# A change to a kernel

A Trainium2 kernel in Tile. Each change is traced through the code before it is run; then its result is given, and at the end why.

## The inputs

From the reference program:

~~~python
D_MODEL = 1024
BATCH = 1
SEQ = 1024
DEPTH = 1
SSD_D_INNER = 1024
SSD_HEAD_DIM = 64
SSD_HEADS = SSD_D_INNER // SSD_HEAD_DIM
SSD_GROUPS = 2
SSD_D_STATE = 128
SSD_CONV = 4
SSD_CHUNK = 128
SSD_CONV_DIM = SSD_D_INNER + 2 * SSD_GROUPS * SSD_D_STATE
SSD_NORM_EPS = 1e-5
DA_HEADS = 8
DA_HEAD_DIM = 64
DA_WIDTH = DA_HEADS * 2 * DA_HEAD_DIM
ROPE_THETA = 500000.0
ROPE_DIM = DA_HEAD_DIM // 4
Q_BLOCK = 128
SUBLN_EPS = 1e-5
D_FF = 2816
FFN_CONV = 3
N_BRANCH = 2
NORM_EPS = 1e-6
IN_SPLITS = (
    SSD_D_INNER,
    SSD_D_INNER + SSD_CONV_DIM,
    SSD_D_INNER + SSD_CONV_DIM + SSD_HEADS,
    SSD_D_INNER + SSD_CONV_DIM + SSD_HEADS + DA_WIDTH,
    SSD_D_INNER + SSD_CONV_DIM + SSD_HEADS + 2 * DA_WIDTH,
    SSD_D_INNER + SSD_CONV_DIM + SSD_HEADS + 3 * DA_WIDTH,
)
IN_WIDTH = SSD_D_INNER + SSD_CONV_DIM + SSD_HEADS + 3 * DA_WIDTH + N_BRANCH * D_MODEL
kernel_name = 'hybrid_ssd_diffattn_gated_convffn'
~~~

The reference program's inputs, by name, type and shape:

~~~text
x: float32 [1, 1024, 1024]
c: float32 [1, 1024]
w_ada: float32 [1, 1024, 6144]
b_ada: float32 [1, 6144]
pre_norm1_w: float32 [1, 1024]
w_in: float32 [1, 1024, 7696]
conv_ssd_w: float32 [1, 4, 1536]
conv_ssd_b: float32 [1, 1536]
dt_bias: float32 [1, 16]
a_log: float32 [1, 16]
d_skip: float32 [1, 16]
ssd_norm_w: float32 [1, 1024]
w_ssd_o: float32 [1, 1024, 1024]
lambda_q1: float32 [1, 64]
lambda_k1: float32 [1, 64]
lambda_q2: float32 [1, 64]
lambda_k2: float32 [1, 64]
subln_w: float32 [1, 128]
w_attn_o: float32 [1, 1024, 1024]
w_out: float32 [1, 1024, 1024]
post_norm1_w: float32 [1, 1024]
pre_norm2_w: float32 [1, 1024]
w_up: float32 [1, 1024, 5632]
conv_ffn_w: float32 [1, 3, 5632]
conv_ffn_b: float32 [1, 5632]
w_down: float32 [1, 2816, 1024]
post_norm2_w: float32 [1, 1024]
~~~

## The kernel

This version passes the check below. Parts that the changes do not touch are left out, as marked.

~~~python
import math
from contextlib import ExitStack
import numpy as np
import concourse.bass as bass
import concourse.tile as tile
from concourse import mybir
from concourse._compat import with_exitstack
F32 = mybir.dt.float32
F32R = mybir.dt.float32r
AF = mybir.ActivationFunctionType
ALU = mybir.AluOpType
AX = mybir.AxisListType
P = 128
D = 1024
S = 1024
HALF = 512
KD = D // P
NH = 16
NFF = 22
# ... lines 20 to 22 left out
V_B1S, V_B1C, V_PN1, V_CW, V_CB, V_SN, V_SUB, V_FW, V_FB = 0, 8, 16, 24, 72, 84, 92, 93, 225
NVEC = 269
R_DTB, R_AL, R_DS, R_LAM = 0, 16, 32, 48
NROW = 48 + 256
class Slots:
# ... lines 28 to 31 left out
    def get(self, name, dtype=F32, shape=(P, D)):
        k = self.free_list.pop(0)
        t = self.pool.tile(list(shape), dtype, tag=f"s{k}", name=name, bufs=1)
        self.of[id(t)] = (k, t)
        return t
    def put(self, *tiles):
        for t in tiles:
            k, _ = self.of.pop(id(t))
            self.free_list.append(k)
@with_exitstack
def kernel_body(ctx: ExitStack, tc: tile.TileContext, a: dict, out: bass.AP, dbg=None):
    nc = tc.nc
    V, A, G, T, SP = nc.vector, nc.scalar, nc.gpsimd, nc.tensor, nc.sync
    cp = ctx.enter_context(tc.tile_pool(name="cp", bufs=1))
    wp = ctx.enter_context(tc.tile_pool(name="wp", bufs=1))
    sp = ctx.enter_context(tc.tile_pool(name="sp", bufs=1))
    pp = ctx.enter_context(tc.tile_pool(name="pp", bufs=1, space=bass.MemoryType.PSUM))
    dp = ctx.enter_context(tc.tile_pool(name="dp", bufs=1, space=bass.MemoryType.DRAM))
    SL = Slots(sp, NSLOT)
    def const(name, shape, dtype=F32):
        return cp.tile(shape, dtype, tag=name, name=name)
    def ps_mm(name):
        return pp.tile([P, 2, HALF], F32, tag="mm", name=name, bufs=2)
    def ps_wa(name):
        return pp.tile([P, HALF], F32, tag="wa", name=name, bufs=2)
    def ps_wb(name):
        return pp.tile([P, HALF], F32, tag="wb", name=name, bufs=1)
    def ps_wc(name):
        return pp.tile([P, HALF], F32, tag="wc", name=name, bufs=1)
    def split(hi, lo, raw):
        A.activation(hi, raw, AF.Copy)
        V.tensor_tensor(lo, raw, hi.bitcast(F32), op=ALU.subtract)
    def load_block(ap, name):
        raw = wp.tile([P, KD, P], F32, tag="wraw", name=f"{name}_raw", bufs=3)
        SP.dma_start(raw.rearrange("p k c -> p (k c)"), ap)
        hi = wp.tile([P, KD, P], F32R, tag="whi", name=f"{name}_hi", bufs=4)
        lo = wp.tile([P, KD, P], F32R, tag="wlo", name=f"{name}_lo", bufs=4)
        split(hi, lo, raw)
        return hi, lo
    def load_moving(src, k0, nk, c0, w, name):
        raw = wp.tile([P, nk, w], F32, tag="wraw", name=f"{name}_raw", bufs=3)
        SP.dma_start(raw, src[k0 * P : (k0 + nk) * P, c0 : c0 + w].rearrange("(k p) c -> p k c", p=P))
        hi = wp.tile([P, nk, w], F32R, tag="whi", name=f"{name}_hi", bufs=4)
        lo = wp.tile([P, nk, w], F32R, tag="wlo", name=f"{name}_lo", bufs=4)
        split(hi, lo, raw)
        return hi, lo
    def mm3(ps, pairs):
        n = len(pairs)
        for i, ((lh, ll), (rh, rl)) in enumerate(pairs):
            T.matmul(ps, lh, rh, start=(i == 0), stop=False)
            T.matmul(ps, lh, rl, start=False, stop=False)
            T.matmul(ps, ll, rh, start=False, stop=(i == n - 1))
    def block_half(ps, w, x, half):
        mm3(ps, [((w[0][:, k, :], w[1][:, k, :]), (x[k][half][:, 0, :], x[k][half][:, 1, :])) for k in range(KD)])
    def new_hl(name):
        return SL.get(name, F32R, (P, 2, HALF))
# ... lines 88 to 99 stand in the diff
    SP.dma_start(tri, a["tri"])
    maskneg = const("maskneg", [P, P])
    SP.dma_start(maskneg, a["maskneg"])
    selr = const("selr", [32, NH])
# ... lines 104 to 179 stand in the diff
        A.activation(u, pf, AF.Identity, scale=cw[:, 3:4], bias=vec[:, V_CB + b : V_CB + b + 1])
        for d in (1, 2, 3):
            V.scalar_tensor_tensor(u[:, d:], pf[:, : S - d], cw[:, 3 - d : 4 - d], u[:, d:], op0=ALU.mult, op1=ALU.add)
        o = SL.get(f"xbcT{b}")
        A.activation(o, u, AF.Silu)
        xbcT.append(o)
    SL.put(*cu)
    xsT, BT, CT = xbcT[:8], xbcT[8:10], xbcT[10:12]
# ... lines 188 to 213 stand in the diff
        for i in range(8):
            ps = ps_mm(f"z{c0}_{i}")[:, 0, :wdt]
            half, q = divmod(i, 4)
            tsl = slice(q * P, (q + 1) * P)
            mm3(ps, [((hT[k][half][:, 0, tsl], hT[k][half][:, 1, tsl]), (wz[k // 2][0][:, k % 2, :], wz[k // 2][1][:, k % 2, :])) for k in range(KD)])
            lo = 0
            if c0 == 0:
                lo = NH
                V.tensor_tensor(dtr[:, i, :], ps[:, :NH], rows[:, R_DTB : R_DTB + NH], op=ALU.add)
# ... lines 223 to 229 left out
    CH = 8 * NH
# ... lines 231 to 237 left out
    V.tensor_scalar(t1, t0, 2.0, None, op0=ALU.add)
    V.reciprocal(t1, t1)
    V.tensor_tensor(t0, t0, t1, op=ALU.mult)
    V.tensor_tensor(t1, t0, t0, op=ALU.mult)
    dtf = f(dt)
    V.tensor_scalar(dtf, t1, 2.0 / 15, 2.0 / 13, op0=ALU.mult, op1=ALU.add)
    for m in (11, 9, 7, 5, 3, 1):
        V.tensor_tensor(dtf, dtf, t1, op=ALU.mult)
        V.tensor_scalar(dtf, dtf, 2.0 / m, None, op0=ALU.add)
    V.tensor_tensor(dtf, dtf, t0, op=ALU.mult)
    V.scalar_tensor_tensor(dtf, x_, 0.0, dtf, op0=ALU.max, op1=ALU.add)
    A.activation(aexp, rows[:, R_AL : R_AL + NH], AF.Exp)
    V.scalar_tensor_tensor(la, dt, -1.0, aexp[:, None, :].broadcast_to([P, 8, NH]), op0=ALU.mult, op1=ALU.mult)
    pa = ps_wa("acum_ps")
# ... lines 252 to 257 stand in the diff
    A.activation(f(dte), f(dte), AF.Exp)
    hi_r = hi_t
    V.tensor_copy(hi_r, acum)
    V.tensor_copy(acx[:, :, :NH], hi_r.bitcast(F32))
    V.tensor_tensor(acx[:, :, NH:], acum, hi_r.bitcast(F32), op=ALU.subtract)
    acT = SL.get("acT", F32R, (P, S))
    for half in range(2):
        pt = ps_wa(f"acT_ps{half}")
        for q in range(4):
            T.transpose(pt[:32, q * P : (q + 1) * P], acx[:, 4 * half + q, :], ident)
        V.tensor_copy(acT[:32, half * HALF : (half + 1) * HALF], pt[:32, :])
    SL.put(hi_t)
    dump("dt", dtf)
    dump("acum", f(acum))
    GW = HALF
    RH = NH // 2
# ... lines 274 to 279 stand in the diff
    zt = SL.get("zt")
    ssy = const("ssy", [P, 8, 2])
    v3 = lambda t: t.rearrange("p (h d) -> p h d", d=64)
    bc64 = lambda t: t[:, :, None].broadcast_to([P, RH, 64])
    for c in range(8):
        tok = slice(c * P, (c + 1) * P)
        y = yt[c % 2]
        SP.dma_start(zt, zd[c])
        for g in range(2):
            hs = slice(g * RH, (g + 1) * RH)
            gs = slice(g * GW, (g + 1) * GW)
# ... lines 291 to 298 stand in the diff
            T.matmul(pc[:, :P], BT[g][:, tok], CT[g][:, tok], start=True, stop=True)
            T.transpose(pc[:, P : 2 * P], BT[g][:, tok], ident)
            V.tensor_tensor(cbm[:, g, :], pc[:, :P], tri, op=ALU.mult)
            A.copy(btok[:, g, :], pc[:, P : 2 * P])
            for b4 in range(2):
                pb = ps_wa(f"pb{c}_{g}_{b4}")
                for r in range(4):
                    h = g * RH + 4 * b4 + r
# ... lines 307 to 316 stand in the diff
            V.tensor_tensor(y[:, gs], py, y[:, gs], op=ALU.add)
            pn, po = prev[c % 2], prev[(c + 1) % 2]
            if c > 0:
                pq = ps_wc(f"po{c}_{g}")
                T.matmul(pq, CT[g][:, tok], po[:, g, :], start=True, stop=True)
                V.tensor_tensor(v3(tt[:, gs]), v3(pq), bc64(ea[:, c, hs]), op=ALU.mult)
                G.tensor_tensor(y[:, gs], y[:, gs], tt[:, gs], op=ALU.add)
            if c < 7:
                pst = ps_wc(f"pst{c}_{g}")
                T.matmul(pst, btok[:, g, :], xdd[:, gs], start=True, stop=True)
                if c > 0:
                    G.tensor_tensor(v3(pn[:, g, :]), v3(po[:, g, :]), bc64(cd[:, c, hs]), op=ALU.mult)
                    V.tensor_tensor(pn[:, g, :], pst, pn[:, g, :], op=ALU.add)
                else:
                    A.copy(pn[:, g, :], pst)
        V.tensor_tensor(y, y, zt, op=ALU.mult)
        for g in range(2):
            A.activation(tt[:, g * GW : (g + 1) * GW], y[:, g * GW : (g + 1) * GW], AF.Square, accum_out=ssy[:, c, g : g + 1])
        rstd_of(ssy[:, c, :], ssy[:, c, :], 1.0 / (4 * GW), 1e-5)
# ... lines 336 to 342 stand in the diff
            ps = ps_mm(f"v{vh}_{i}")[:, 0, :]
# ... lines 344 to 363 stand in the diff
        for q in range(4):
            SP.dma_start(yr[q], yd[4 * half + q])
        for k in range(KD):
            ps = ps_wa(f"ytr{k}_{half}")
            for q in range(4):
                T.transpose(ps[:, q * P : (q + 1) * P], yr[q][:, k * P : (k + 1) * P], ident)
            nw = vec[:, V_SN + k : V_SN + k + 1]
# ... lines 371 to 378 stand in the diff
        w = load_block(a["w_ssd_o"][j], f"wso{j}")
        ps = ps_mm(f"so{j}")
        SP.dma_start(gth, gsd[j])
        for half in range(2):
            block_half(ps[:, half, :], w, yT, half)
# ... lines 384 to 404 stand in the diff
    lams = const("lams", [P, 2])
    nlam = const("nlam", [P, 1])
    rl = rows[:, R_LAM : R_LAM + 256].rearrange("p (a b d) -> p a b d", a=2, b=2)
    V.tensor_tensor(lamt, rl[:, :, 0, :], rl[:, :, 1, :], op=ALU.mult)
    V.reduce_sum(lams, lamt, axis=AX.X)
    A.activation(lams, lams, AF.Exp)
    V.tensor_tensor(nlam, lams[:, 1:2], lams[:, 0:1], op=ALU.subtract)
# ... lines 412 to 425 stand in the diff
    aTs = [SL.get(f"aT{i}", F32, (P, 2, 4, P)) for i in range(1)]
    osb = SL.get("osb", F32, (P, 2, 4, P))
# ... lines 428 to 433 stand in the diff
                ps = ps_wa(f"{wn}p{j}_{half}")
                block_half(ps, w, hT, half)
                A.activation(qf[:, half * HALF : (half + 1) * HALF], ps, AF.Copy, scale=0.125 if t == 0 else 1.0)
            V.stream_shuffle(sw, qf, perm)
# ... lines 438 to 444 stand in the diff
    coef = const("coef", [P, 2])
# ... lines 446 to 452 stand in the diff
                i = 4 * grp + qi
                L = (i + 1) * P
                bq = i % 2
                tsl = slice(i * P, (i + 1) * P)
                pr = pt_[bq]
                for s in range(2):
                    rsl = slice(64 * s, 64 * s + 64)
# ... lines 460 to 466 stand in the diff
                V.reciprocal(rsm[:, qi, :], ssum[:, bq, :])
                V.scalar_tensor_tensor(coef[:, bq : bq + 1], ssum[:, bq, 0:1], nlam, rsm[:, qi, 1:2], op0=ALU.mult, op1=ALU.mult)
                V.scalar_tensor_tensor(pr[0][:, :L], pr[1][:, :L], coef[:, bq : bq + 1], pr[0][:, :L], op0=ALU.mult, op1=ALU.add)
                for k0 in range(0, i + 1, 4):
                    nk = min(4, i + 1 - k0)
                    ptr = ps_wb(f"at{j}_{i}_{k0}")
                    at = aTs[0][:, (k0 // 4 + i) % 2]
                    for k in range(nk):
                        T.transpose(ptr[:, k * P : (k + 1) * P], pr[0][:, (k0 + k) * P : (k0 + k + 1) * P], ident)
# ... lines 476 to 482 stand in the diff
            V.tensor_tensor(sqt, rsm[:, :, 0], rsm[:, :, 0], op=ALU.mult)
            V.tensor_tensor(sqt, sqt, sso, op=ALU.mult)
            rstd_of(sqt, sqt, 1.0 / P, 1e-5)
            V.tensor_tensor(sqt, sqt, rsm[:, :, 0], op=ALU.mult)
            V.tensor_tensor(ob, po, sqt[:, :, None].broadcast_to([P, 4, P]), op=ALU.mult)
            ptr = ps_wb(f"ot{j}_{grp}")
            for qi in range(4):
                T.transpose(ptr[:, qi * P : (qi + 1) * P], ob[:, qi, :], ident)
            oe = osb[:, 1].rearrange("p q d -> p (q d)")
            A.activation(oe, ptr, AF.Copy, scale=subw)
            SP.dma_start(atd[j][:, grp * HALF : (grp + 1) * HALF], oe)
    def gate_att(j):
        w = load_block(a["w_gate"][8 + j], f"wga{j}")
        for half in range(2):
            ps = ps_wa(f"ga{j}_{half}")
            block_half(ps, w, hT, half)
# ... lines 499 to 510 stand in the diff
        for j in range(8):
            SP.dma_start(dbg["att"][j], atd[j])
    if dbg is not None and "ms" in dbg:
        for j in range(8):
            SP.dma_start(dbg["ms"][j], msd[j])
    oT = [[new_hl(f"oT{k}_{h}") for h in range(2)] for k in range(KD)]
    stg = [SL.get(f"stg{i}") for i in range(2)]
    for half in range(2):
# ... lines 519 to 522 left out
    mT = [[new_hl(f"mT{k}_{h}") for h in range(2)] for k in range(KD)]
    gth = SL.get("gth2")
    mst = SL.get("mst")
    mt = SL.get("mt")
    for j in range(8):
        w = load_block(a["w_attn_o"][j], f"wao{j}")
        ps = ps_mm(f"ao{j}")
        SP.dma_start(gth, gad[j])
        SP.dma_start(mst, msd[j])
        for half in range(2):
            block_half(ps[:, half, :], w, oT, half)
            hsl = slice(half * HALF, (half + 1) * HALF)
            V.scalar_tensor_tensor(mt[:, hsl], gth[:, hsl], 1.0, ps[:, half, :], op0=ALU.add, op1=ALU.mult)
            V.tensor_tensor(mt[:, hsl], mt[:, hsl], mst[:, hsl], op=ALU.add)
            split(mT[j][half][:, 0, :], mT[j][half][:, 1, :], mt[:, hsl])
# ... lines 538 to 550 stand in the diff
    rsm2 = const("rsm2", [P, 8])
    for half in range(2):
# ... lines 553 to 594 stand in the diff
                T.transpose(ps[:, q * P : (q + 1) * P], xr[q][:, k * P : (k + 1) * P], ident)
            A.copy(h2T[k][half][:, 0, :], ps)
# ... lines 597 to 603 stand in the diff
    for fb in range(NFF):
        g_ = ug[fb % 2]
        v_ = uv[0]
        for u, b in ((g_, fb), (v_, NFF + fb)):
            w = load_block(a["w_up"][b], f"wu{b}")
            ps = ps_mm(f"up{b}")
            for half in range(2):
                block_half(ps[:, half, :], w, h2T, half)
            pf = ps.rearrange("p h t -> p (h t)")
# ... lines 613 to 615 left out
                V.scalar_tensor_tensor(u[:, d:], pf[:, : S - d], fw[:, 2 - d : 3 - d], u[:, d:], op0=ALU.mult, op1=ALU.add)
        A.activation(g_, g_, AF.Gelu_apprx_tanh)
        V.tensor_tensor(g_, g_, v_, op=ALU.mult)
        gT[fb] = new_hl(f"gT{fb}")
        split(gT[fb][:, 0, :], gT[fb][:, 1, :], g_[:, :HALF])
        SP.dma_start(gd[fb], g_[:, HALF:])
    SL.put(*ug, *uv)
    for k in range(KD):
# ... lines 624 to 632 stand in the diff
    for half in range(2):
        if half == 1:
            old = gT
            gT = [None] * NFF
            for fb in range(NFF):
                SL.put(old[fb])
            for fb in range(NFF):
                gT[fb] = new_hl(f"gU{fb}")
                st = gst[:, fb % 2, :]
                SP.dma_start(st, gd[fb])
                split(gT[fb][:, 0, :], gT[fb][:, 1, :], st)
        for ch in range(2):
            if ch == 0:
                acs = [ps_wa(f"fx{half}_0"), ps_wa(f"fx{half}_1"), ps_wb(f"fx{half}_2"), ps_wc(f"fx{half}_3")]
# ... lines 647 to 677 stand in the diff
        w.reshape(8, 128, -1, 128).transpose(2, 1, 0, 3).reshape(w.shape[1] // 128, 128, 1024)
    )
    cols = lambda v: v.reshape(-1, 128).T
    w_in = f("w_in")
    z, xbc, dtc, q, k, v, gates = np.split(w_in, [1024, 2560, 2576, 3600, 4624, 5648], axis=1)
    b_ada = f("b_ada")
    taps = lambda w: w.reshape(w.shape[0], -1, 128).transpose(2, 1, 0).reshape(128, -1)
    vec = np.concatenate(
        [cols(b_ada[:1024]), cols(b_ada[1024:2048]), cols(f("pre_norm1_w")), taps(f("conv_ssd_w")), cols(f("conv_ssd_b")),
         cols(f("ssd_norm_w")), cols(f("subln_w")), taps(f("conv_ffn_w")), cols(f("conv_ffn_b"))], axis=1)
    rows = np.concatenate([f("dt_bias"), f("a_log"), f("d_skip"), f("lambda_q1"), f("lambda_k1"), f("lambda_q2"), f("lambda_k2")])[None]
    norms = np.stack([f("post_norm1_w"), f("pre_norm2_w"), f("pre_norm2_w"), f("post_norm2_w")])
# ... lines 690 to 693 left out
    ropc = np.ones((128, 1024), np.float32)
    rops = np.zeros((128, 1024), np.float32)
# ... lines 696 to 737 left out
~~~

## The check

Each version is built for the chip and then run in the instruction-level simulator with its race detector on. The run must end, and the outputs must be finite and agree with the reference within bounds. A version can fail by a data race, a semaphore race, a deadlock, NaN or inf, wrong values, a read of memory that it has not written, or a refusal by the build. The simulator fills memory that was never written with NaN and refuses most reads of bytes that still belong to an earlier tile. Tile gives a tile its slot at its first write; tiles of one tag take their slots in the order in which the code first writes them, while other ready work may be reordered; a deadlock over slots is found when the kernel is built.

## Change 1, to the kernel above

~~~diff
--- before.py
+++ after.py
@@ -88,12 +88,96 @@
     def dump(name, ap):
         if dbg is not None and name in dbg:
             SP.dma_start(dbg[name], ap)
+    cT = const("cT", [P, KD])
+    SP.dma_start(cT, a["cT"])
     ident = const("ident", [P, P])
     SP.dma_start(ident, a["ident"])
-    cT = const("cT", [P, KD])
-    SP.dma_start(cT, a["cT"])
     vec = const("vec", [P, NVEC])
     SP.dma_start(vec, a["vec"])
+    ones = const("ones", [P, P])
+    V.memset(ones, 1.0)
+    nhalf = const("nhalf", [P, 8])
+    V.memset(nhalf, -0.5)
+    def rstd_of(dst, ss, mean_scale, eps):
+        V.tensor_scalar(dst, ss, mean_scale, eps, op0=ALU.mult, op1=ALU.add)
+        G.tensor_tensor(dst, dst, nhalf[:, : dst.shape[-1]], op=ALU.pow)
+    scl = const("scl", [P, KD])
+    A.activation(scl, cT, AF.Silu)
+    xhT = [SL.get(f"xhT{k}") for k in range(KD)]
+    hT = [[new_hl(f"hT{k}_{h}") for h in range(2)] for k in range(KD)]
+    ss1 = const("ss1", [P, 8])
+    rs1 = const("rs1", [P, 8])
+    xts = [SL.get(f"xt{i}") for i in range(8)]
+    junk = SL.get("junk0")
+    adat = [SL.get(f"adat{i}", F32, (P, 4, 2, P)) for i in range(4)]
+    acc0 = [SL.get(f"acc0_{i}", F32, (P, 2, P)) for i in range(2)]
+    vev = SL.get("vev", F32, (P, 2, HALF))
+    sh1 = const("sh1", [P, KD])
+    a1 = const("a1", [P, KD])
+    def load_x(half):
+        for q in range(4):
+            i = 4 * half + q
+            SP.dma_start(xts[i], a["x"][i * P : (i + 1) * P, :])
+    def norm_x(half):
+        for q in range(4):
+            i = 4 * half + q
+            A.activation(junk, xts[i], AF.Square, accum_out=ss1[:, i : i + 1])
+        hs = slice(4 * half, 4 * half + 4)
+        rstd_of(rs1[:, hs], ss1[:, hs], 1.0 / D, 1e-6)
+        for q in range(4):
+            i = 4 * half + q
+            V.tensor_scalar(xts[i], xts[i], rs1[:, i : i + 1], None, op0=ALU.mult)
+    def load_mod(j):
+        for b in range(2):
+            for g in range(2):
+                SP.dma_start(
+                    adat[(2 * j + b) % 4][:, :, g, :],
+                    a["w_ada"][b * HALF : (b + 1) * HALF, g * D + j * P : g * D + (j + 1) * P].rearrange("(k p) c -> p k c", p=P),
+                )
+    def mod(j):
+        acc = acc0[j % 2]
+        for k in range(KD):
+            wt = adat[(2 * j + k // 4) % 4][:, k % 4]
+            if k == 0:
+                V.tensor_scalar(acc, wt, scl[:, 0:1], None, op0=ALU.mult)
+            else:
+                V.scalar_tensor_tensor(acc, wt, scl[:, k : k + 1], acc, op0=ALU.mult, op1=ALU.add)
+        mp = ps_wb(f"mod{j}")
+        for g in range(2):
+            T.matmul(mp[:, 2 * g : 2 * g + 2], acc[:, g, :], ones[:, 0:2], start=True, stop=True)
+        V.tensor_tensor(sh1[:, j : j + 1], mp[:, 0:1], vec[:, V_B1S + j : V_B1S + j + 1], op=ALU.add)
+        V.tensor_tensor(a1[:, j : j + 1], mp[:, 2:3], vec[:, V_B1C + j : V_B1C + j + 1], op=ALU.add)
+        V.scalar_tensor_tensor(a1[:, j : j + 1], a1[:, j : j + 1], 1.0, vec[:, V_PN1 + j : V_PN1 + j + 1], op0=ALU.add, op1=ALU.mult)
+    def make_h(k, half):
+        ps = ps_wc(f"xtr{k}_{half}")
+        for q in range(4):
+            T.transpose(ps[:, q * P : (q + 1) * P], xts[4 * half + q][:, k * P : (k + 1) * P], ident)
+        xh = xhT[k][:, half * HALF : (half + 1) * HALF]
+        A.activation(hT[k][half][:, 0, :], ps, AF.Identity, scale=a1[:, k : k + 1], bias=sh1[:, k : k + 1])
+        V.tensor_scalar(xh, ps, a1[:, k : k + 1], sh1[:, k : k + 1], op0=ALU.mult, op1=ALU.add)
+        V.tensor_tensor(hT[k][half][:, 1, :], xh, hT[k][half][:, 0, :].bitcast(F32), op=ALU.subtract)
+    load_x(0)
+    load_mod(0)
+    norm_x(0)
+    load_x(1)
+    norm_x(1)
+    w0 = [load_block(a["w_xbc"][0], "wx0"), load_block(a["w_xbc"][1], "wx1"), load_block(a["w_gate"][0], "wgs0")]
+    px0 = [ps_mm("xbc0"), ps_mm("xbc1")]
+    pg0 = [ps_wa("gs0_0"), ps_wa("gs0_1")]
+    for k in range(KD):
+        if k + 1 < KD:
+            load_mod(k + 1)
+        mod(k)
+        for half in range(2):
+            make_h(k, half)
+            for b in range(3):
+                o = px0[b][:, half, :] if b < 2 else pg0[half]
+                wh, wl = w0[b][0][:, k, :], w0[b][1][:, k, :]
+                xh_, xl_ = hT[k][half][:, 0, :], hT[k][half][:, 1, :]
+                T.matmul(o, wh, xh_, start=(k == 0), stop=False)
+                T.matmul(o, wh, xl_, start=False, stop=False)
+                T.matmul(o, wl, xh_, start=False, stop=(k == KD - 1))
+    SL.put(junk, *adat, *acc0, *xts, *xhT)
     rows = const("rows", [P, NROW])
     SP.dma_start(rows, a["rows"].broadcast_to([P, NROW]))
     tri = const("tri", [P, P])
@@ -104,76 +188,32 @@
     SP.dma_start(selr, a["sel"])
     sel = const("sel_r", [32, NH], F32R)
     V.tensor_copy(sel, selr)
-    ones = const("ones", [P, P])
-    V.memset(ones, 1.0)
-    nhalf = const("nhalf", [P, 8])
-    V.memset(nhalf, -0.5)
-    def rstd_of(dst, ss, mean_scale, eps):
-        V.tensor_scalar(dst, ss, mean_scale, eps, op0=ALU.mult, op1=ALU.add)
-        G.tensor_tensor(dst, dst, nhalf[:, : dst.shape[-1]], op=ALU.pow)
-    scl = const("scl", [P, KD])
-    A.activation(scl, cT, AF.Silu)
-    def ada_col(g, acc):
-        for k in range(KD):
-            wt = wp.tile([P, D], F32, tag="wraw", name=f"ada{g}_{k}", bufs=3)
-            SP.dma_start(wt, a["w_ada"][k * P : (k + 1) * P, g * D : (g + 1) * D])
-            if k == 0:
-                V.tensor_scalar(acc, wt, scl[:, 0:1], None, op0=ALU.mult)
-            else:
-                V.scalar_tensor_tensor(acc, wt, scl[:, k : k + 1], acc, op0=ALU.mult, op1=ALU.add)
-    acc_sh = SL.get("acc_sh")
-    acc_sc = SL.get("acc_sc")
-    ada_col(0, acc_sh)
-    ada_col(1, acc_sc)
-    xhT = [SL.get(f"xhT{k}") for k in range(KD)]
-    hT = [[new_hl(f"hT{k}_{h}") for h in range(2)] for k in range(KD)]
-    ss1 = const("ss1", [P, 8])
-    rs1 = const("rs1", [P, 8])
-    xts = [SL.get(f"xt{i}") for i in range(4)]
-    junk = SL.get("junk0")
+    zd = [dp.tile([P, D], F32, tag=f"zd{i}", name=f"zd{i}") for i in range(8)]
+    vd = [dp.tile([P, D], F32, tag=f"vd{i}", name=f"vd{i}") for i in range(8)]
+    yd = [dp.tile([P, D], F32, tag=f"yd{i}", name=f"yd{i}") for i in range(8)]
+    gsd = [dp.tile([P, S], F32, tag=f"gsd{j}", name=f"gsd{j}") for j in range(8)]
+    gad = [dp.tile([P, S], F32, tag=f"gad{j}", name=f"gad{j}") for j in range(8)]
+    msd = [dp.tile([P, S], F32, tag=f"msd{j}", name=f"msd{j}") for j in range(8)]
+    atd = [dp.tile([P, S], F32, tag=f"atd{j}", name=f"atd{j}") for j in range(8)]
+    x1d = [dp.tile([P, D], F32, tag=f"x1d{i}", name=f"x1d{i}") for i in range(8)]
+    gd = [dp.tile([P, HALF], F32, tag=f"gd{i}", name=f"gd{i}") for i in range(NFF)]
+    rowd = [dp.tile([1, D], F32, tag=f"rowd{i}", name=f"rowd{i}") for i in range(4)]
+    def gate_out(ps, half, dst):
+        e = vev[:, half, :]
+        A.activation(e, ps, AF.Tanh, scale=0.5)
+        SP.dma_start(dst[:, half * HALF : (half + 1) * HALF], e)
     for half in range(2):
-        for q in range(4):
-            i = 4 * half + q
-            SP.dma_start(xts[q], a["x"][i * P : (i + 1) * P, :])
-            A.activation(junk, xts[q], AF.Square, accum_out=ss1[:, i : i + 1])
-        hs = slice(4 * half, 4 * half + 4)
-        rstd_of(rs1[:, hs], ss1[:, hs], 1.0 / D, 1e-6)
-        for q in range(4):
-            i = 4 * half + q
-            V.tensor_scalar(xts[q], xts[q], rs1[:, i : i + 1], None, op0=ALU.mult)
-        for k in range(KD):
-            ps = ps_wa(f"xtr{k}_{half}")
-            for q in range(4):
-                T.transpose(ps[:, q * P : (q + 1) * P], xts[q][:, k * P : (k + 1) * P], ident)
-            A.copy(xhT[k][:, half * HALF : (half + 1) * HALF], ps)
-    mp = ps_wb("modps")
-    mpv = mp.rearrange("p (a j b) -> p a j b", a=2, b=2)
-    for t, acc in enumerate((acc_sh, acc_sc)):
-        for j in range(KD):
-            T.matmul(mpv[:, t, j, :], acc[:, j * P : (j + 1) * P], ones[:, 0:2], start=True, stop=True)
-    sh1 = const("sh1", [P, KD])
-    a1 = const("a1", [P, KD])
-    V.tensor_tensor(sh1, mpv[:, 0, 0:KD, 0], vec[:, V_B1S : V_B1S + KD], op=ALU.add)
-    V.tensor_tensor(a1, mpv[:, 1, 0:KD, 0], vec[:, V_B1C : V_B1C + KD], op=ALU.add)
-    V.scalar_tensor_tensor(a1, a1, 1.0, vec[:, V_PN1 : V_PN1 + KD], op0=ALU.add, op1=ALU.mult)
-    for half in range(2):
-        for k in range(KD):
-            xs_ = xhT[k][:, half * HALF : (half + 1) * HALF]
-            A.activation(hT[k][half][:, 0, :], xs_, AF.Identity, scale=a1[:, k : k + 1], bias=sh1[:, k : k + 1])
-            V.tensor_scalar(xs_, xs_, a1[:, k : k + 1], sh1[:, k : k + 1], op0=ALU.mult, op1=ALU.add)
-            V.tensor_tensor(hT[k][half][:, 1, :], xs_, hT[k][half][:, 0, :].bitcast(F32), op=ALU.subtract)
-    SL.put(acc_sh, acc_sc, junk, *xts, *xhT)
-    if dbg is not None and "hT" in dbg:
-        for k in range(KD):
-            for h in range(2):
-                SP.dma_start(dbg["hT"][k, h], hT[k][h].bitcast(F32))
+        gate_out(pg0[half], half, gsd[0])
     cu = [SL.get(f"cu{i}") for i in range(2)]
     xbcT = []
     for b in range(12):
-        w = load_block(a["w_xbc"][b], f"wx{b}")
-        ps = ps_mm(f"xbc{b}")
-        for half in range(2):
-            block_half(ps[:, half, :], w, hT, half)
+        if b < 2:
+            ps = px0[b]
+        else:
+            w = load_block(a["w_xbc"][b], f"wx{b}")
+            ps = ps_mm(f"xbc{b}")
+            for half in range(2):
+                block_half(ps[:, half, :], w, hT, half)
         pf = ps.rearrange("p h t -> p (h t)")
         u = cu[b % 2]
         cw = vec[:, V_CW + 4 * b : V_CW + 4 * b + 4]
@@ -188,26 +228,16 @@
     if dbg is not None and "xbcT" in dbg:
         for b in range(12):
             SP.dma_start(dbg["xbcT"][b], xbcT[b])
-    zd = [dp.tile([P, D], F32, tag=f"zd{i}", name=f"zd{i}") for i in range(8)]
-    vd = [dp.tile([P, D], F32, tag=f"vd{i}", name=f"vd{i}") for i in range(8)]
-    yd = [dp.tile([P, D], F32, tag=f"yd{i}", name=f"yd{i}") for i in range(8)]
-    gsd = [dp.tile([P, S], F32, tag=f"gsd{j}", name=f"gsd{j}") for j in range(8)]
-    gad = [dp.tile([P, S], F32, tag=f"gad{j}", name=f"gad{j}") for j in range(8)]
-    msd = [dp.tile([P, S], F32, tag=f"msd{j}", name=f"msd{j}") for j in range(8)]
-    atd = [dp.tile([P, S], F32, tag=f"atd{j}", name=f"atd{j}") for j in range(8)]
-    x1d = [dp.tile([P, D], F32, tag=f"x1d{i}", name=f"x1d{i}") for i in range(8)]
-    gd = [dp.tile([P, HALF], F32, tag=f"gd{i}", name=f"gd{i}") for i in range(NFF)]
-    rowd = [dp.tile([1, D], F32, tag=f"rowd{i}", name=f"rowd{i}") for i in range(4)]
     sm1 = SL.get("sm1", F32, (P, 8, 8, NH))
     sm2 = SL.get("sm2", F32, (P, 1024))
     hi_t = SL.get("hi_t", F32R, (P, 8, NH))
     dtr, dt, la, acum, ea, cd, dte, sp0_ = (sm1[:, n] for n in range(8))
     acx = sm2[:, 0:256].rearrange("p (c h) -> p c h", c=8)
     sp1_ = sm2[:, 256:384]
+    nacum = sm2[:, 896:1024].rearrange("p (c h) -> p c h", c=8)
     cbm = sm2[:, 384:640].rearrange("p (g l) -> p g l", g=2)
     btok = sm2[:, 640:896].rearrange("p (g l) -> p g l", g=2)
     ev = [SL.get(f"ev{i}", F32, (P, 2, HALF)) for i in range(2)]
-    vev = [SL.get(f"vev{i}", F32, (P, 2, HALF)) for i in range(1)]
     n_ev = 0
     for c0, wdt in ((0, 346), (346, 346), (692, 348)):
         wz = [load_moving(a["w_zdt"], 2 * kp, 2, c0, wdt, f"wz{c0}_{kp}") for kp in range(4)]
@@ -252,6 +282,7 @@
     T.matmul(pa[:, :CH], tri, f(la), start=True, stop=True)
     T.matmul(pa[:, CH : 2 * CH], ones, f(la), start=True, stop=True)
     V.tensor_copy(f(acum), pa[:, :CH])
+    V.tensor_scalar(f(nacum), pa[:, :CH], -1.0, None, op0=ALU.mult)
     A.activation(f(ea), f(acum), AF.Exp)
     A.activation(f(cd), pa[:, CH : 2 * CH], AF.Exp)
     V.tensor_tensor(f(dte), pa[:, CH : 2 * CH], f(acum), op=ALU.subtract)
@@ -274,6 +305,7 @@
     yt = [SL.get(f"yt{i}") for i in range(2)]
     xd = SL.get("xd")
     xdd = SL.get("xdd")
+    xtk = SL.get("xtk")
     M = [SL.get(f"M{g}", F32, (P, RH, P)) for g in range(2)]
     prev = [SL.get(f"prev{i}", F32, (P, 2, GW)) for i in range(2)]
     tt = SL.get("tt")
@@ -291,8 +323,9 @@
             px = ps_wa(f"px{c}_{g}")
             for j in range(4):
                 T.transpose(px[:, j * P : (j + 1) * P], xsT[4 * g + j][:, tok], ident)
-            V.tensor_tensor(v3(y[:, gs]), v3(px), bc64(rows[:, R_DS + g * RH : R_DS + (g + 1) * RH]), op=ALU.mult)
-            V.tensor_tensor(v3(xd[:, gs]), v3(px), bc64(dt[:, c, hs]), op=ALU.mult)
+            A.copy(xtk[:, gs], px)
+            V.tensor_tensor(v3(xd[:, gs]), v3(xtk[:, gs]), bc64(dt[:, c, hs]), op=ALU.mult)
+            G.tensor_tensor(v3(y[:, gs]), v3(xtk[:, gs]), bc64(rows[:, R_DS + g * RH : R_DS + (g + 1) * RH]), op=ALU.mult)
             if c < 7:
                 G.tensor_tensor(v3(xdd[:, gs]), v3(xd[:, gs]), bc64(dte[:, c, hs]), op=ALU.mult)
             pc = ps_wa(f"pc{c}_{g}")
@@ -307,10 +340,9 @@
                     T.matmul(pb[:, r * P : (r + 1) * P], sel[:, h : h + 1].broadcast_to([32, P]), acT[:32, tok], start=True, stop=True)
                 for r in range(4):
                     h = g * RH + 4 * b4 + r
-                    V.tensor_scalar(M[g][:, 4 * b4 + r, :], pb[:, r * P : (r + 1) * P], acum[:, c, h : h + 1], 0.0, op0=ALU.subtract, op1=ALU.min)
+                    A.activation(M[g][:, 4 * b4 + r, :], pb[:, r * P : (r + 1) * P], AF.Exp, bias=nacum[:, c, h : h + 1])
                 mv = M[g][:, 4 * b4 : 4 * b4 + 4, :]
-                A.activation(mv, mv, AF.Exp)
-                V.tensor_tensor(mv, mv, cbm[:, g : g + 1, :].broadcast_to([P, 4, P]), op=ALU.mult)
+                V.scalar_tensor_tensor(mv, mv, 1.0, cbm[:, g : g + 1, :].broadcast_to([P, 4, P]), op0=ALU.min, op1=ALU.mult)
             py = ps_wb(f"py{c}_{g}")
             for r in range(RH):
                 T.matmul(py[:, r * 64 : (r + 1) * 64], M[g][:, r, :], xd[:, g * GW + r * 64 : g * GW + (r + 1) * 64], start=True, stop=True)
@@ -336,7 +368,7 @@
         for g in range(2):
             V.tensor_scalar(y[:, g * GW : (g + 1) * GW], y[:, g * GW : (g + 1) * GW], ssy[:, c, g : g + 1], 0.5, op0=ALU.mult, op1=ALU.mult)
         SP.dma_start(yd[c], y)
-    SL.put(*yt, xd, xdd, *M, *prev, tt, zt, acT, sm1, sm2, *xbcT)
+    SL.put(*yt, xd, xdd, xtk, *M, *prev, tt, zt, acT, sm1, sm2, *xbcT)
     for vh in range(2):
         wv = [load_moving(a["w_v"], 2 * kp, 2, vh * HALF, HALF, f"wv{vh}_{kp}") for kp in range(4)]
         for i in range(8):
@@ -344,20 +376,45 @@
             half, q = divmod(i, 4)
             tsl = slice(q * P, (q + 1) * P)
             mm3(ps, [((hT[k][half][:, 0, tsl], hT[k][half][:, 1, tsl]), (wv[k // 2][0][:, k % 2, :], wv[k // 2][1][:, k % 2, :])) for k in range(KD)])
-            e = vev[0][:, i % 2, :]
+            e = vev[:, i % 2, :]
             A.copy(e, ps)
             SP.dma_start(vd[i][:, vh * HALF : (vh + 1) * HALF], e)
-    def gate_block(j, wname, dst):
-        w = load_block(a["w_gate"][j], f"{wname}{j}")
-        return w
-    for j in range(8):
+    acc = SL.get("acc_r")
+    adas = [SL.get(f"adas{i}") for i in range(2)]
+    def ada_unit(u):
+        r, k = divmod(u, KD)
+        g = r + 2
+        wt = adas[u % 2]
+        SP.dma_start(wt, a["w_ada"][k * P : (k + 1) * P, g * D : (g + 1) * D])
+        if k == 0:
+            V.tensor_scalar(acc, wt, scl[:, 0:1], None, op0=ALU.mult)
+        else:
+            V.scalar_tensor_tensor(acc, wt, scl[:, k : k + 1], acc, op0=ALU.mult, op1=ALU.add)
+        if k < KD - 1:
+            return
+        brow = adas[0]
+        SP.dma_start(brow, a["b_ada"][0:1, g * D : (g + 1) * D].broadcast_to([P, D]))
+        if g != 3:
+            SP.dma_start(adas[1], a["norms"][r : r + 1, :].broadcast_to([P, D]))
+        for half in range(2):
+            pr = ps_wb(f"adar{g}_{half}")
+            hsl = slice(half * HALF, (half + 1) * HALF)
+            T.matmul(pr, ones, acc[:, hsl], start=True, stop=True)
+            V.tensor_tensor(brow[:, hsl], pr, brow[:, hsl], op=ALU.add)
+        if g != 3:
+            V.scalar_tensor_tensor(brow, brow, 1.0 if g == 4 else 0.0, adas[1], op0=ALU.add, op1=ALU.mult)
+        SP.dma_start(rowd[r], brow[0:1, :])
+    n_ada = 0
+    for j in range(1, 8):
         w = load_block(a["w_gate"][j], f"wgs{j}")
         ps = ps_mm(f"gs{j}")
         for half in range(2):
             block_half(ps[:, half, :], w, hT, half)
-            e = vev[0][:, half, :]
-            A.activation(e, ps[:, half, :], AF.Tanh, scale=0.5)
-            SP.dma_start(gsd[j][:, half * HALF : (half + 1) * HALF], e)
+            gate_out(ps[:, half, :], half, gsd[j])
+        if j >= 4:
+            for _ in range(2):
+                ada_unit(n_ada)
+                n_ada += 1
     yT = [[new_hl(f"yT{k}_{h}") for h in range(2)] for k in range(KD)]
     yr = [SL.get(f"yr{i}") for i in range(4)]
     for half in range(2):
@@ -371,8 +428,6 @@
             A.activation(yT[k][half][:, 0, :], ps, AF.Copy, scale=nw)
             V.scalar_tensor_tensor(yT[k][half][:, 1, :], ps, nw, yT[k][half][:, 0, :].bitcast(F32), op0=ALU.mult, op1=ALU.subtract)
     SL.put(*yr)
-    acc = SL.get("acc_r")
-    brow = SL.get("brow")
     gth = SL.get("gth")
     mout = SL.get("mout")
     for j in range(8):
@@ -384,21 +439,11 @@
             hsl = slice(half * HALF, (half + 1) * HALF)
             V.scalar_tensor_tensor(mout[:, hsl], gth[:, hsl], 1.0, ps[:, half, :], op0=ALU.add, op1=ALU.mult)
         SP.dma_start(msd[j], mout)
-    for r, g in enumerate((2, 3, 4, 5)):
-        ada_col(g, acc)
-        for half in range(2):
-            pr = ps_wb(f"adar{g}_{half}")
-            hsl = slice(half * HALF, (half + 1) * HALF)
-            T.matmul(pr, ones, acc[:, hsl], start=True, stop=True)
-            if half == 0:
-                SP.dma_start(brow, a["b_ada"][0:1, g * D : (g + 1) * D].broadcast_to([P, D]))
-            V.tensor_tensor(brow[:, hsl], pr, brow[:, hsl], op=ALU.add)
-        if g != 3:
-            nrm = gth
-            SP.dma_start(nrm, a["norms"][r : r + 1, :].broadcast_to([P, D]))
-            V.scalar_tensor_tensor(brow, brow, 1.0 if g == 4 else 0.0, nrm, op0=ALU.add, op1=ALU.mult)
-        SP.dma_start(rowd[r], brow[0:1, :])
-    SL.put(acc, brow, gth, mout, *vev)
+        for _ in range(3):
+            ada_unit(n_ada)
+            n_ada += 1
+    assert n_ada == 32
+    SL.put(acc, *adas, gth, mout, vev)
     for k in range(KD):
         SL.put(*yT[k])
     lamt = const("lamt", [P, 2, 64])
@@ -412,14 +457,16 @@
     V.tensor_scalar(nlam, nlam, -LAM_INIT, None, op0=ALU.add)
     subw = const("subw", [P, 1])
     V.tensor_scalar(subw, vec[:, V_SUB : V_SUB + 1], 1.0 - LAM_INIT, None, op0=ALU.mult)
-    vt = [SL.get(f"vt{i}") for i in range(8)]
-    for i in range(8):
-        SP.dma_start(vt[i], vd[i])
+    vt = [SL.get(f"vt{i}", F32, (P, 8, P)) for i in range(2)]
     ropc = SL.get("ropc")
     rops = SL.get("rops")
     SP.dma_start(ropc, a["ropc"])
     SP.dma_start(rops, a["rops"])
-    qk = [[SL.get(f"qk{s}_{t}", F32R) for t in range(4)] for s in range(2)]
+    qst = [[SL.get(f"qst{b}_{s}", F32R) for s in range(2)] for b in range(2)]
+    kst = [[SL.get(f"kst{b}_{s}", F32R) for s in range(2)] for b in range(2)]
+    klo = [SL.get(f"klo{b}", F32R) for b in range(2)]
+    thi = SL.get("thi", F32R)
+    tlo = SL.get("tlo", F32R)
     qf = SL.get("qf")
     sw = SL.get("sw")
     pt_ = [[SL.get(f"p{b}_{s}") for s in range(2)] for b in range(2)]
@@ -428,6 +475,9 @@
     gev = SL.get("gev", F32, (P, 2, HALF))
     perm = [(i + 8) % 16 if i < 16 else i for i in range(32)]
     def qk_pair(j):
+        b = j % 2
+        for kt in range(8):
+            SP.dma_start(vt[b][:, kt, :], vd[kt][:, j * P : (j + 1) * P])
         for t, wn in enumerate(("w_q", "w_k")):
             w = load_block(a[wn][j], f"{wn}{j}")
             for half in range(2):
@@ -438,7 +488,17 @@
             G.tensor_tensor(qf, qf, ropc, op=ALU.mult)
             V.tensor_tensor(sw, sw, rops, op=ALU.mult)
             V.tensor_tensor(qf, qf, sw, op=ALU.add)
-            split(qk[j % 2][2 * t], qk[j % 2][2 * t + 1], qf)
+            if t == 0:
+                split(thi, tlo, qf)
+                SP.dma_start(qst[b][0][0:64, :].bitcast(F32), thi[0:64, :].bitcast(F32))
+                SP.dma_start(qst[b][0][64:128, :].bitcast(F32), tlo[0:64, :].bitcast(F32))
+                SP.dma_start(qst[b][1][64:128, :].bitcast(F32), thi[64:128, :].bitcast(F32))
+                SP.dma_start(qst[b][1][0:64, :].bitcast(F32), tlo[64:128, :].bitcast(F32))
+            else:
+                split(thi, klo[b], qf)
+                for s in range(2):
+                    SP.dma_start(kst[b][s][0:64, :].bitcast(F32), thi[64 * s : 64 * s + 64, :].bitcast(F32))
+                    SP.dma_start(kst[b][s][64:128, :].bitcast(F32), thi[64 * s : 64 * s + 64, :].bitcast(F32))
     ssum = const("ssum", [P, 2, 2])
     nmx = const("nmx", [P, 2, 2])
     rsm = const("rsm", [P, 4, 2])
@@ -446,7 +506,7 @@
     sso = const("sso", [P, 4])
     sqt = const("sqt", [P, 4])
     def attend(j):
-        qh, ql, kh, kl = qk[j % 2]
+        qs_, ks_, kl = qst[j % 2], kst[j % 2], klo[j % 2]
         for grp in range(2):
             po = ps_wc(f"o{j}_{grp}").rearrange("p (q d) -> p q d", d=P)
             for qi in range(4):
@@ -460,7 +520,8 @@
                     sc = ps_mm(f"sc{j}_{i}_{s}").rearrange("p h t -> p (h t)")
                     for n0 in range(0, L, HALF):
                         n1 = min(L, n0 + HALF)
-                        mm3(sc[:, n0:n1], [((qh[rsl, tsl], ql[rsl, tsl]), (kh[rsl, n0:n1], kl[rsl, n0:n1]))])
+                        T.matmul(sc[:, n0:n1], qs_[s][:, tsl], ks_[s][:, n0:n1], start=True, stop=False)
+                        T.matmul(sc[:, n0:n1], qs_[s][rsl, tsl], kl[rsl, n0:n1], start=False, stop=True)
                     V.tensor_tensor(sc[:, i * P : L], sc[:, i * P : L], maskneg, op=ALU.add)
                     V.reduce_max(nmx[:, bq, s : s + 1], sc[:, :L], axis=AX.X, negate=True)
                     A.activation(pr[s][:, :L], sc[:, :L], AF.Exp, bias=nmx[:, bq, s : s + 1], accum_out=ssum[:, bq, s : s + 1])
@@ -476,7 +537,7 @@
                     A.copy(at[:, :nk].rearrange("p k q -> p (k q)"), ptr[:, : nk * P])
                     for k in range(nk):
                         kt = k0 + k
-                        T.matmul(po[:, qi, :], at[:, k, :], vt[kt][:, j * P : (j + 1) * P], start=(kt == 0), stop=(kt == i))
+                        T.matmul(po[:, qi, :], at[:, k, :], vt[j % 2][:, kt, :], start=(kt == 0), stop=(kt == i))
             ob = osb[:, 0]
             for qi in range(4):
                 A.activation(ob[:, qi, :], po[:, qi, :], AF.Square, accum_out=sso[:, qi : qi + 1])
@@ -499,12 +560,14 @@
             A.activation(gev[:, half, :], ps, AF.Tanh, scale=0.5)
             SP.dma_start(gad[j][:, half * HALF : (half + 1) * HALF], gev[:, half, :])
     qk_pair(0)
+    ga = {2: (0,), 3: (1,), 4: (2,), 5: (3,), 6: (4,), 7: (5, 6, 7)}
     for j in range(8):
         attend(j)
         if j < 7:
             qk_pair(j + 1)
-        gate_att(j)
-    SL.put(*vt, ropc, rops, *qk[0], *qk[1], qf, sw, *pt_[0], *pt_[1], *aTs, osb, gev)
+        for t in ga.get(j, ()):
+            gate_att(t)
+    SL.put(*vt, ropc, rops, *qst[0], *qst[1], *kst[0], *kst[1], *klo, thi, tlo, qf, sw, *pt_[0], *pt_[1], *aTs, osb, gev)
     for k in range(KD):
         SL.put(*hT[k])
     if dbg is not None and "att" in dbg:
@@ -538,13 +601,20 @@
     SL.put(*stg, gth, mst, mt)
     for k in range(KD):
         SL.put(*oT[k])
+    wo = [[None] * 4 for _ in range(2)]
+    for kp in range(4):
+        wo[0][kp] = load_moving(a["w_out"], 2 * kp, 2, 0, HALF, f"wo0_{kp}")
+    for kp in range(4):
+        raw = wp.tile([P, 2, HALF], F32, tag="wraw", name=f"wo1_{kp}_raw", bufs=3)
+        SP.dma_start(raw, a["w_out"][2 * kp * P : (2 * kp + 2) * P, HALF:].rearrange("(k p) c -> p k c", p=P))
+        wo[1][kp] = (new_hl(f"wo1_{kp}_hi"), new_hl(f"wo1_{kp}_lo"))
+        split(*wo[1][kp], raw)
     g1r = SL.get("g1r")
     sh2r = SL.get("sh2r")
     a2r = SL.get("a2r")
     for t, r in ((g1r, 0), (sh2r, 1), (a2r, 2)):
         SP.dma_start(t, rowd[r].broadcast_to([P, D]))
     h2T = [[None, None] for k in range(KD)]
-    mix0 = [SL.get(f"mix0_{i}", F32, (P, 2, HALF)) for i in range(2)]
     xr = [SL.get(f"xr{i}") for i in range(4)]
     tm = SL.get("tm")
     ssm = const("ssm", [P, 8, 2])
@@ -553,42 +623,25 @@
         for k in range(KD):
             h2T[k][half] = new_hl(f"h2T{k}_{half}")
         for q in range(4):
-            SP.dma_start(xr[q], a["x"][(4 * half + q) * P : (4 * half + q + 1) * P, :])
-        for ch in range(2):
-            if ch == 0:
-                acs = [ps_wa(f"mx{half}_0"), ps_wa(f"mx{half}_1"), ps_wb(f"mx{half}_2"), ps_wc(f"mx{half}_3")]
-            else:
-                mmx = [ps_mm(f"my{half}_{i}") for i in range(2)]
-                acs = [mmx[i // 2][:, i % 2, :] for i in range(4)]
-            for kp in range(4):
-                wo = load_moving(a["w_out"], 2 * kp, 2, ch * HALF, HALF, f"wo{half}_{ch}_{kp}")
-                for q in range(4):
-                    tsl = slice(q * P, (q + 1) * P)
-                    for kk in range(2):
-                        k = 2 * kp + kk
-                        m = mT[k][half]
-                        T.matmul(acs[q], m[:, 0, tsl], wo[0][:, kk, :], start=(k == 0), stop=False)
-                        T.matmul(acs[q], m[:, 0, tsl], wo[1][:, kk, :], start=False, stop=False)
-                        T.matmul(acs[q], m[:, 1, tsl], wo[0][:, kk, :], start=False, stop=(k == KD - 1))
-            for q in range(4):
-                i = 4 * half + q
-                A.activation(tm[:, :HALF], acs[q], AF.Square, accum_out=ssm[:, i, ch : ch + 1])
-                if ch == 0:
-                    A.copy(mix0[q // 2][:, q % 2, :], acs[q])
-        for q in range(4):
             i = 4 * half + q
+            tsl = slice(q * P, (q + 1) * P)
             x1 = xr[q]
+            SP.dma_start(x1, a["x"][i * P : (i + 1) * P, :])
+            ps = ps_mm(f"mix{i}")
+            for ch in range(2):
+                mm3(ps[:, ch, :], [((mT[k][half][:, 0, tsl], mT[k][half][:, 1, tsl]), (wo[ch][k // 2][0][:, k % 2, :], wo[ch][k // 2][1][:, k % 2, :])) for k in range(KD)])
+                A.activation(tm[:, ch * HALF : (ch + 1) * HALF], ps[:, ch, :], AF.Square, accum_out=ssm[:, i, ch : ch + 1])
+            pf = ps.rearrange("p h t -> p (h t)")
             V.tensor_tensor(rsm2[:, i : i + 1], ssm[:, i, 0:1], ssm[:, i, 1:2], op=ALU.add)
             rstd_of(rsm2[:, i : i + 1], rsm2[:, i : i + 1], 1.0 / (4 * D), 1e-6)
             V.tensor_scalar(rsm2[:, i : i + 1], rsm2[:, i : i + 1], 0.5, None, op0=ALU.mult)
-            V.scalar_tensor_tensor(tm[:, :HALF], mix0[q // 2][:, q % 2, :], rsm2[:, i : i + 1], g1r[:, :HALF], op0=ALU.mult, op1=ALU.mult)
-            V.scalar_tensor_tensor(tm[:, HALF:], acs[q], rsm2[:, i : i + 1], g1r[:, HALF:], op0=ALU.mult, op1=ALU.mult)
+            V.scalar_tensor_tensor(tm, pf, rsm2[:, i : i + 1], g1r, op0=ALU.mult, op1=ALU.mult)
             V.tensor_tensor(x1, x1, tm, op=ALU.add)
             SP.dma_start(x1d[i], x1)
             A.activation(tm, x1, AF.Square, accum_out=ssm[:, i, 0:1])
             rstd_of(rsm2[:, i : i + 1], ssm[:, i, 0:1], 1.0 / D, 1e-6)
             V.scalar_tensor_tensor(x1, x1, rsm2[:, i : i + 1], a2r, op0=ALU.mult, op1=ALU.mult)
-            G.tensor_tensor(x1, x1, sh2r, op=ALU.add)
+            V.tensor_tensor(x1, x1, sh2r, op=ALU.add)
         for k in range(KD):
             ps = ps_wa(f"h2tr{k}_{half}")
             for q in range(4):
@@ -597,7 +650,9 @@
             V.tensor_tensor(h2T[k][half][:, 1, :], ps, h2T[k][half][:, 0, :].bitcast(F32), op=ALU.subtract)
         for k in range(KD):
             SL.put(mT[k][half])
-    SL.put(*mix0, *xr, tm, g1r, sh2r, a2r)
+    SL.put(*xr, tm, g1r, sh2r, a2r)
+    for kp in range(4):
+        SL.put(*wo[1][kp])
     gT = [None] * NFF
     ug = [SL.get(f"ug{i}") for i in range(2)]
     uv = [SL.get(f"uv{i}") for i in range(1)]
@@ -624,9 +679,9 @@
         SL.put(*h2T[k])
     g2r = SL.get("g2r")
     SP.dma_start(g2r, rowd[3].broadcast_to([P, D]))
-    f0 = [SL.get(f"f0_{i}", F32, (P, 2, HALF)) for i in range(2)]
-    x1r = [SL.get(f"x1r{i}") for i in range(2)]
-    tf = SL.get("tf")
+    fo = [SL.get(f"fo{i}") for i in range(4)]
+    x1r = [SL.get(f"x1r{i}") for i in range(4)]
+    tf = SL.get("tf", F32, (P, HALF))
     gst = SL.get("gst", F32, (P, 2, HALF))
     ssf = const("ssf", [P, 8, 2])
     rsf = const("rsf", [P, 8])
@@ -647,31 +702,37 @@
             else:
                 mmx = [ps_mm(f"fy{half}_{i}") for i in range(2)]
                 acs = [mmx[i // 2][:, i % 2, :] for i in range(4)]
+            last = half == 1 and ch == 1
+            wd = {}
+            sched = []
             for kp in range(NFF // 2):
-                wd = load_moving(a["w_down"], 2 * kp, 2, ch * HALF, HALF, f"wd{half}_{ch}_{kp}")
-                for q in range(4):
-                    tsl = slice(q * P, (q + 1) * P)
-                    for kk in range(2):
-                        k = 2 * kp + kk
-                        T.matmul(acs[q], gT[k][:, 0, tsl], wd[0][:, kk, :], start=(k == 0), stop=False)
-                        T.matmul(acs[q], gT[k][:, 0, tsl], wd[1][:, kk, :], start=False, stop=False)
-                        T.matmul(acs[q], gT[k][:, 1, tsl], wd[0][:, kk, :], start=False, stop=(k == NFF - 1))
+                if not last or kp < NFF // 2 - 3:
+                    sched += [(kp, q) for q in range(4)]
+            if last:
+                sched += [(kp, q) for q in range(4) for kp in range(NFF // 2 - 3, NFF // 2)]
+            for kp, q in sched:
+                if kp not in wd:
+                    wd[kp] = load_moving(a["w_down"], 2 * kp, 2, ch * HALF, HALF, f"wd{half}_{ch}_{kp}")
+                tsl = slice(q * P, (q + 1) * P)
+                for kk in range(2):
+                    k = 2 * kp + kk
+                    wh, wl = wd[kp][0][:, kk, :], wd[kp][1][:, kk, :]
+                    T.matmul(acs[q], gT[k][:, 0, tsl], wh, start=(k == 0), stop=False)
+                    T.matmul(acs[q], gT[k][:, 0, tsl], wl, start=False, stop=False)
+                    T.matmul(acs[q], gT[k][:, 1, tsl], wh, start=False, stop=(k == NFF - 1))
+            csl = slice(ch * HALF, (ch + 1) * HALF)
             for q in range(4):
                 i = 4 * half + q
-                A.activation(tf[:, :HALF], acs[q], AF.Square, accum_out=ssf[:, i, ch : ch + 1])
+                A.activation(tf, acs[q], AF.Square, accum_out=ssf[:, i, ch : ch + 1])
+                V.tensor_tensor(fo[q][:, csl], acs[q], g2r[:, csl], op=ALU.mult)
                 if ch == 0:
-                    A.copy(f0[q // 2][:, q % 2, :], acs[q])
-        for q in range(4):
-            i = 4 * half + q
-            x1 = x1r[q % 2]
-            SP.dma_start(x1, x1d[i])
-            r_ = rsf[:, i : i + 1]
-            V.tensor_tensor(r_, ssf[:, i, 0:1], ssf[:, i, 1:2], op=ALU.add)
-            rstd_of(r_, r_, 1.0 / D, 1e-6)
-            V.scalar_tensor_tensor(tf[:, :HALF], f0[q // 2][:, q % 2, :], r_, g2r[:, :HALF], op0=ALU.mult, op1=ALU.mult)
-            V.scalar_tensor_tensor(tf[:, HALF:], acs[q], r_, g2r[:, HALF:], op0=ALU.mult, op1=ALU.mult)
-            V.tensor_tensor(x1, x1, tf, op=ALU.add)
-            SP.dma_start(out[i * P : (i + 1) * P, :], x1)
+                    SP.dma_start(x1r[q], x1d[i])
+                    continue
+                r_ = rsf[:, i : i + 1]
+                V.tensor_tensor(r_, ssf[:, i, 0:1], ssf[:, i, 1:2], op=ALU.add)
+                rstd_of(r_, r_, 1.0 / D, 1e-6)
+                V.scalar_tensor_tensor(fo[q], fo[q], r_, x1r[q], op0=ALU.mult, op1=ALU.add)
+                SP.dma_start(out[i * P : (i + 1) * P, :], fo[q])
 def host_arrays(i):
     f = lambda n: np.ascontiguousarray(i[n])[0]
     blocks = lambda w: np.ascontiguousarray(
~~~

### Trace

1. The diff in order.
 - Prologue: `ones`, `nhalf`, `rstd_of`, `scl` move up. `xts` grows to 8 slots; `adat` (4) and `acc0` (2) are new, and `vev` moves up. `load_mod`/`mod`/`make_h` replace `ada_col` on groups 0 and 1. `px0` takes both "mm" tiles, `pg0` both "wa", `mp` "wb", `xtr` "wc".
 - DRAM tiles move up; `gate_out` is new; xbc blocks 0 and 1 come from `px0`.
 - `nacum` is `sm2[:, 896:1024]`; `xtk` is a new slot; Exp runs before the clamp.
 - `ada_unit` spreads groups 2 to 5 over the gate and `w_ssd_o` loops.
 - Attention: `vt` per head, `qst`/`kst`/`klo`/`thi`/`tlo`, two score matmuls, gates rescheduled by `ga`.
 - `w_out`: resident `wo`, one "mm" tile per token block.
 - `w_down`: `sched`, `fo`, four `x1r`.

2. PSUM in the prologue. "mm" is 2 tiles of 2 banks, "wa" 2 banks, "wb" 1, "wc" 1: 8 banks. Could a third tile of a held tag be needed before release? The loop asks only for `ps_wb` and `ps_wc`. `pg0` is read by `gate_out` before any other `ps_wa`; `px0[0]` is read at b=0, and `xbc2` is asked for at b=2. No cycle.

3. Accumulation there. At k=0 each of six outputs starts its own bank: `px0[b][:, half, :]` is one of two banks, `pg0[half]` one. `stop` falls at k=7. `mp` holds two groups in one bank, columns 0:2 and 2:4, each one matmul with `start=True`. The Trainium skill's PSUM page says such a start clears bits over the bank, not data, so columns 0:2 survive. That closes it.

4. `adat` indices. j=0 writes tiles 0, 1; `load_mod(1)` writes 2, 3; `load_mod(2)` writes 0, 1 after `mod(0)` read them in code order; `mod(7)` reads tiles 14%4=2 and 3, written by `load_mod(7)`. `wt` is [P,2,P], as is `acc`. Column 0 of each pair feeds `sh1[:, j]`, column 2 feeds `a1[:, j]`, both before `make_h(j)`. `scl` and `vec` are written earlier, under those names.

5. Weights. `w0` holds three of four "whi"/"wlo" buffers until the k loop ends; `wx2` takes the fourth. Three `wraw` tiles are released by their splits. Fine.

6. Slots. Is there room? `NSLOT` is left out, but the old attention held hT 16, vt 8, rope 2, qk 8, qf and sw 2, pt 4, aT, osb, gev 3: 43, so `NSLOT` is at least 43. New SSD scan: hT 16, xbcT 12, sm 2, vev 1, acT 1, yt 2, xd/xdd/xtk 3, M 2, prev 2, tt, zt 2: 43. `hi_t` is put earlier; the release of `ev` is in left-out lines. Attention now: 16+2+2+12+2+4+3=41. Prologue: 8+16+8+1+4+2+1=40. `w_out`: 16+8+3+8+5=40. All at or below 43 if `ev` is released there.

7. `sm2` bytes. acx 0:256, sp1_ 256:384, cbm 384:640, btok 640:896, nacum 896:1024: disjoint. `nacum` is written from `pa` before the scan reads it.

8. Exp before the clamp. Old: subtract, min 0, Exp. New: Exp of `pb + nacum`, then `op0=ALU.min` with 1.0, then the mask in `cbm`. For l at or above s the exponent is not positive and both forms agree. For l below s it is the sum of dt·exp(a_log) between them, and above about 88 the Exp becomes inf. `min(inf, 1.0)` is 1.0 and times the zero of `cbm` is 0, so nothing non-finite leaves the `scalar_tensor_tensor`. No NaN arises, as pb and nacum are finite. An inf in `M` for the time between the two instructions is possible; the input draws are not printed. This stays open only if an intermediate inf counts.

9. `ada_unit`. Counts: j=4..7 give 8, eight rounds of 3 give 24: 32, and the assert holds. At k=7, `wt` is `adas[1]`; `brow = adas[0]` last held k=6, already consumed, and `adas[1]` takes norms after the k=7 read. Rows r=0..3 use norms row r as before. `acc` is reset at the next k=0 after the two matmuls read it. Closed by tile dependencies.

10. Scores. `qst[0]` is q_hi of head half 0 in rows 0:64 and q_lo in 64:128; `qst[1]` has lo in 0:64 and hi in 64:128. `kst[s]` carries k_hi twice. The first matmul, K=128, gives hi·hi + lo·hi. The second takes `qs_[s][rsl]`, which is hi for both s, against `kl[rsl]`: hi·lo. The three products of `mm3` are all there, with start then stop. Could two row tiles write one bank together? The first occupies all row groups, so the second overlaps its rows; within a bank it is an ordered pair on TensorE.

11. Copies into `qst`/`kst`. Both sides are bitcast to F32, so the sync-issued DMA does not cast; the skill's DMA page allows casts only from GpSimd. The bits come from `split`, already rounded. Whether the builder asks more of a float32r operand's producer no printed line shows. Partitions 0:64 and 64:128 are all written for each tile.

12. `vt[b][:, kt, :]` gets `vd[kt]` columns j·128, for j+1 in the other buffer during `attend(j)`'s successor; reads use `vt[j % 2]`. `ga` covers 0 to 7 once, before `hT` is put.

13. `w_out`. `wo[0]` keeps all four "whi"/"wlo" buffers; `wo[1]` lives in slots, and no other load comes until `w_up`, after the last read. `wo1` split shapes are [P,2,HALF]. `tm` is written by two Squares, then whole by `scalar_tensor_tensor`; `pf` spans the two banks of `ps`.

14. `w_down`. For the last pass kp 0..7 run for each q, then q by q kp 8, 9, 10: three loads live of four. k=0 starts, k=21 stops for every q. `fo[q]` holds acs·g2r in both halves before `r_` and `x1r[q]` are applied; `x1r` was loaded at ch 0. Sum matches the old formula.

15. Weighing. No certain fault appears. The riskiest new access is the unclamped Exp into `M`, closed by `op0=ALU.min` before any matmul reads it; next, the DMA-written float32r operands, where the two bitcasts avoid a cast and the bits are rounded in `split`, and what more the builder asks stays open. The forecast is a pass, with an intermediate inf the main residue.

Verdict before the run: it passes the check (chance of passing: 66 in 100).

### Result

The version produced NaN or inf.

~~~text
NonfiniteError: dt.float32@pb0_1_1_2209_set+256:[[512, 128], [1, 128]]_acted has 286 nonfinite elements, 1.74560546875%
~~~

## Trying a fix

Step 8 found it: `pb0_1_1` at +256 is c=0, g=1, b4=1, r=2, so head 14. The Exp with `bias=nacum` makes 286 of its 128·128 elements non-finite, 1.7456%, before `ALU.min` runs. The exponent needs its bound first; `min(pb, acum)` gives it in one instruction for four heads.

~~~diff
--- before.py
+++ after.py
@@ -339,8 +339,10 @@
                     h = g * RH + 4 * b4 + r
                     T.matmul(pb[:, r * P : (r + 1) * P], sel[:, h : h + 1].broadcast_to([32, P]), acT[:32, tok], start=True, stop=True)
+                mv = M[g][:, 4 * b4 : 4 * b4 + 4, :]
+                h0 = g * RH + 4 * b4
+                V.tensor_tensor(mv, pb.rearrange("p (r l) -> p r l", r=4), acum[:, c, h0 : h0 + 4][:, :, None].broadcast_to([P, 4, P]), op=ALU.min)
                 for r in range(4):
-                    h = g * RH + 4 * b4 + r
-                    A.activation(M[g][:, 4 * b4 + r, :], pb[:, r * P : (r + 1) * P], AF.Exp, bias=nacum[:, c, h : h + 1])
-                mv = M[g][:, 4 * b4 : 4 * b4 + 4, :]
+                    h = h0 + r
+                    A.activation(M[g][:, 4 * b4 + r, :], M[g][:, 4 * b4 + r, :], AF.Exp, bias=nacum[:, c, h : h + 1])
                 V.scalar_tensor_tensor(mv, mv, 1.0, cbm[:, g : g + 1, :].broadcast_to([P, 4, P]), op0=ALU.min, op1=ALU.mult)
             py = ps_wb(f"py{c}_{g}")
~~~

`min(pb, acum) + nacum` equals the old `min(pb - acum, 0)`, so no exponent is positive and Exp stays at about 1 or below. `M` is written in place, as before the change, and no tile is added; `pb` has only one reader. The later clamp is harmless. The broadcast follows `bc64`. What weighs against a pass is a later fault, in attention, `w_out` or `w_down`, that this early stop hid. Chance of passing: 85 in 100.

The patched version passed the check.

The run confirms that bounding the exponent before the Exp ends the failure and that no later fault appears in the simulator; the patched version was not run on a chip. It cures the overflow. It gives up a little of the change: one VectorE instruction per four heads returns, and the Exp waits for it instead of reading `pb` directly. The `ALU.min` with 1.0 stays, now redundant but for the rounding of the Exp.

## Why change 1 failed

The rule comes from the message: a non-finite result of an activation fails even when it arises only on the way. Before the change, `op0=ALU.subtract, op1=ALU.min` with 0.0 protected these lines, since the masked entries too reached the Exp with an exponent of at most 0.

On a chip (not run) the code's own arithmetic, min(inf, 1.0) = 1.0 and then times a masked zero, would leave M finite; likely only the checker objects.

The trace in hindsight. Step 8 reached the place and the arithmetic: "above about 88 the Exp becomes inf". It left open whether "an intermediate inf counts", and argued from what leaves the `scalar_tensor_tensor`. The stated check lists NaN or inf as a failure of its own, beside the demand for finite outputs, and the message shows that an instruction's own output counts.

Step 15 repeated the error by calling the access "closed by `op0=ALU.min` before any matmul reads it", which answers a question about the final value only.

The other exponents built from `la`, those of `ea`, `cd` and `dte`, are sums of terms that are not positive, so they need no bound. The chunk has 128 tokens, so an average decay near 0.7 per token already passes 88. The input draws are not printed, so from the code alone the overflow could be judged possible, not certain. The slot sums of step 6 recount correctly. Step 9 says a little too much where it gives each of the rows r=0..3 a row of `norms`: at r=1, where g is 3, none is used. This has no part in the failure.

To carry over. When a change moves a clamp from before an Exp to after it, bound the exponent of the masked entries too: the check rejects an inf in an intermediate tile even if the next instruction removes it.
